# A change to a kernel

A Trainium2 kernel in raw Bass. Each change is traced through the code before it is run; then its result is given, and at the end why.

## The inputs

From the reference program:

~~~python
D_MODEL = 1024
BATCH = 1
SEQ = 512
DEPTH = 1
EPS = 1e-6
HG_HEADS = 8
HG_DK = 128
HG_DV = D_MODEL // HG_HEADS
HG_KW = HG_HEADS * HG_DK
HG_VW = HG_HEADS * HG_DV
HG_CHUNK = 32
CONV_WIDTH = D_MODEL
CONV_K = 31
IN_SIZES = (HG_KW, HG_KW, HG_VW, HG_VW, CONV_WIDTH, CONV_WIDTH, D_MODEL, D_MODEL)
IN_SPLITS = tuple(int(s) for s in np.cumsum(IN_SIZES)[:-1])
N_IN = sum(IN_SIZES)
PEER_HEADS = 8
PEER_NKEYS = 128
PEER_EXPERTS = PEER_NKEYS * PEER_NKEYS
PEER_DQ = 256
PEER_TOPK = 16
PEER_BLOCK = 128
DEPTH_2 = 2
N_MIXERS = 3
HEAD_DIM = 64
BLOCK = 128
D_FF = 4 * D_MODEL
A_HEADS = D_MODEL // HEAD_DIM
A_GROUPS = ((128, 1, 6), (512, 4, 5), (2048, 16, 5))
B_HEADS = D_MODEL // (2 * HEAD_DIM)
C_HEADS = D_MODEL // HEAD_DIM
C_KV_HEADS = 4
C_GROUP = C_HEADS // C_KV_HEADS
GRID_W = 64
ROPE_THETA = 10000.0
AXIS_ROPE_DIM = HEAD_DIM // 2
NUM_BUCKETS = 32
REL_MAX_DISTANCE = 1024
REL_BIAS_HEADS = A_HEADS
_drawn_inputs = setup_inputs
def setup_inputs(seed=0):
    out = dict(first_inputs(seed))
    for name, value in second_inputs(seed + 1).items():
        if name != "x":
            out[name + "_2"] = value
    return out
def setup_inputs(seed=0):
    import zlib
    import numpy as np
    out = dict(_drawn_inputs(seed))
    spreads = {}
    factors = {'ada_b': 2.876,
     'norm1_g': 6.731,
     'hg_norm_g': 8.0,
     'conv_b': 7.927,
     'conv_ln_g': 8.0,
     'conv_ln_b': 8.0,
     'norm2_g': 6.133,
     'norm_mix_g_2': 4.848,
     'norm_final_g_2': 8.237,
     'b_lambda_2': 4.903,
     'b_subln_g_2': 46.441,
     'norm_mlp_g_2': 3.424}
    for name, (base, spread) in spreads.items():
        noise = np.random.default_rng([zlib.crc32(name.encode()), seed]).standard_normal(out[name].shape)
        drawn = base * np.exp(spread * noise) if base else spread * noise
        out[name] = jnp.asarray(drawn.astype(out[name].dtype))
    for name, factor in factors.items():
        out[name] = (out[name] * factor).astype(out[name].dtype)
    return out
~~~

## The kernel

This version passes the check below. Parts that the changes do not touch are left out, as marked.

~~~python
from contextlib import ExitStack, contextmanager
import numpy as np
import concourse.bass as bass
from concourse import mybir
from concourse.alu_op_type import AluOpType as ALU
P = 128
T = 512
D = 1024
KT = D // P
TT = T // P
EPS = 1e-6
HEADS = 8
CONV_K = 31
LEVELS = (64, 32, 16, 8, 4, 2, 1)
PEER_HEADS, NKEYS, TOPK = 8, 128, 16
SLOTS = PEER_HEADS * TOPK
A_HEADS = 16
A_GROUPS = ((128, 1, 6), (512, 4, 5), (2048, 16, 5))
B_HEADS = 8
GROUPS = 16
PER_TILE = 7
LAMBDA_INIT = 0.8 - 0.6 * float(np.exp(-0.3))
NEG = -1.0e30
LOWEST = -3.0e38
# ... lines 25 to 35 stand in the diff
                  ("conv_b", 8), ("ln_g", 8), ("ln_b", 8), ("norm2", 8), ("final", 8), ("mix0", 8), ("mix1", 8),
                  ("mlp0", 8), ("mlp1", 8), ("final2", 8), ("subln", 1)):
    COLS[_name] = _n
    _n += _w
NCOLS = _n
RS_NORM = (0, 10, 11, 12, 13, 14, 23, 24)
RS_HEAD, RS_LN, RS_B = 1, 9, 15
SPLIT_NORM = {0: 0, 1: 1, 3: 2, 4: 3, 5: 4, 6: 5}
class Steps:
    def __init__(self, eng, sem):
        self.eng, self.sem, self.count, self.regs = eng, sem, 0, []
    def value(self):
        v = self.count
        for reg, per in self.regs:
            v = reg * per + v
        return v
    def mark(self, ins):
        ins.then_inc(self.sem, 1)
        self.count += 1
    def wait(self):
        self.eng.wait_ge(self.sem, self.value())
# ... lines 57 to 62 stand in the diff
        with self.eng.Fori(0, n) as i:
            self.regs.append((i, per))
            yield i
# ... lines 66 to 72 stand in the diff
    AX = mybir.AxisListType
    v_, s_, g_, t_ = nc.vector, nc.scalar, nc.gpsimd, nc.tensor
    ctx = ExitStack()
    with ctx:
# ... lines 77 to 83 left out
        def sem(name):
            return ctx.enter_context(nc.semaphore(name))
        ps = ctx.enter_context(nc.psum_tensor("ps", [P, 8, 512], F32))
        hT = sb("hT", [P, KT, T])
        BF16 = mybir.dt.bfloat16
        uT, uT_r = both("uT", [P, KT, T])
        ring, ring_r = both("ring", [P, RING, KT, P])
        high_w = sb("high_w", [P, RING, KT, P], F32R)
        sq, sq_r = both("sq", [P, KT, T])
        st = sb("st", [P, 4, T])
        ms, sr, rt, rstd = (st[:, n, :] for n in range(4))
        cc = sb("cc", [P, NCOLS])
        cst = sb("cst", [P, 2 * P])
        ones = sb("ones", [P, P])
        act_out = sb("act_out", [P, 1, T])
        rbs = sb("rbs", [35, 16])
        ada = sb("ada", [P, 48])
        small = sb("small", [P, 96])
# ... lines 102 to 107 left out
        sb("rest", [P, 27520 - 20000 - KT * T])
        ident, iota = cst[:, 0:P], cst[:, P:2 * P]
        def view(at, *shape):
            n = int(np.prod(shape))
            a = arena[:, at:at + n]
            if len(shape) == 1:
                return a
            names = "abcd"[:len(shape)]
            return a.rearrange("p (" + " ".join(names) + ") -> p " + " ".join(names),
                               **{names[k]: shape[k] for k in range(1, len(shape))})
        og, cv, sga, sgb = (view(4096 * n, KT, T) for n in range(4))
        og_r, cv_r, sga_r = parts[:3]
        at = 4096
# ... lines 121 to 127 stand in the diff
        lamt = view(25956, 64)
        qb = view(at, 2, T)
        kb = view(at + 1024, 2, T)
        vb = view(at + 2048, 2, TT, P)
        gb = view(at + 3072, 2, T)
# ... lines 133 to 145 left out
        sg = view(16384, 2, T)
        glu = view(16384 + 1024, T + 32)
        mu = view(16384 + 2048, T)
# ... lines 149 to 191 left out
        w_slot = [sem(f"w_slot{i}") for i in range(RING)]
        hi_ready, lo_ready = sem("hi_ready"), sem("lo_ready")
        gemm_done = sem("gemm_done")
        bank_free = [sem(f"bank_free{i}") for i in range(BANKS)]
        x_in, c_in, in_ready = sem("x_in"), sem("c_in"), sem("in_ready")
        dve_step, ones_set = sem("dve_step"), sem("ones_set")
# ... lines 198 to 203 stand in the diff
        f_ready, lf_ready, b_ready, ek_ready = sem("f_ready"), sem("lf_ready"), sem("b_ready"), sem("ek_ready")
        off_ready, off_done, soff_ready = sem("off_ready"), sem("off_done"), sem("soff_ready")
        d_ready, e_ready, x_ready = sem("d_ready"), sem("e_ready"), sem("x_ready")
        lvl_done, lvl_evac, v_free = sem("lvl_done"), sem("lvl_evac"), sem("v_free")
        o_copied, osq_ready, og_ready = sem("o_copied"), sem("osq_ready"), sem("og_ready")
        cv_ready, mean_done, xc_ready, cvn_ready, cvs_ready = (sem(n) for n in (
            "cv_ready", "mean_done", "xc_ready", "cvn_ready", "cvs_ready"))
        m_ready, lnsq_ready, upre = sem("m_ready"), sem("lnsq_ready"), sem("upre")
        shifted, x_high, warm = sem("shifted"), sem("x_high"), sem("warm")
        sc_done, sc_sb, ky_in = sem("sc_done"), sem("sc_sb"), sem("ky_in")
        gate_in, gate_exp, slot_ready, slot_tr = (sem(n) for n in (
            "gate_in", "gate_exp", "slot_ready", "slot_tr"))
        hot_ready, gmm_done, g_evac, g_out = (sem(n) for n in (
# ... lines 217 to 228 left out
        al_ready, alb_done, alb_sb = sem("al_ready"), sem("alb_done"), sem("alb_sb")
        bsq_ready = sem("bsq_ready")
        out_done, carried = sem("out_done"), sem("carried")
        block = ctx.enter_context(nc.Block())
        def col(name, k=0):
            return cc[:, COLS[name] + k:COLS[name] + k + 1]
        @block.sync
        def _(sp):
            for j in range(RING):
                sp.dma_start(ring[:, j], panels[j]).then_inc(w_slot[j], 16)
            with sp.Fori(0, 8 * Q_END // RING - 1) as i:
# ... lines 240 to 246 stand in the diff
        def _(pe):
            not_split = [8 * Q_HEADS]
            def start_panel(q8, j, split, unit=8):
                if unit == 4:
                    pe.wait_ge(lo_ready, q8 * 4 + (j + 1 - not_split[0]))
                    pe.wait_ge(bank_free[j], q8 * 1 + 0)
                    return
                if split:
                    pe.wait_ge(lo_ready, q8 * 8 + (j + 1 - not_split[0]))
                else:
                    pe.wait_ge(w_slot[j % RING], q8 * 32 + 16 * (j // RING + 1))
                if not (isinstance(q8, int) and q8 * 2 + j // BANKS == 0):
                    pe.wait_ge(bank_free[j % BANKS], q8 * 2 + j // BANKS)
            def panel(q8, j, x, n=T, unit=8, ready=None):
                split = isinstance(x, tuple)
                start_panel(q8, j, split, unit)
                out = ps[:, j % BANKS, 0:n]
                for k in range(KT):
                    if ready:
                        pe.wait_ge(ready[0], ready[1] + k + 1)
                    if split:
                        wh, wl = (w[:, j % RING, k, :] for w in (high_w, ring_r))
                        xh, xl = (part[:, k, :] for part in x)
                        t_.matmul(out, wh, xh, start=(k == 0), stop=False)
                        t_.matmul(out, wh, xl, start=False, stop=False)
                        last = t_.matmul(out, wl, xh, start=False, stop=(k == KT - 1))
                    else:
                        last = t_.matmul(out, ring[:, j % RING, k, :], x[:, k, 0:n], start=(k == 0), stop=(k == KT - 1))
                last.then_inc(gemm_done, 1)
            def panel_tok(q8, j, x):
                start_panel(q8, j, True)
                for tt in range(TT):
                    out = ps[:, j % BANKS, tt * P:(tt + 1) * P]
                    for k in range(KT):
# ... lines 281 to 284 left out
                        last = t_.matmul(out, xh, wl, start=False, stop=(k == KT - 1))
                last.then_inc(gemm_done, 1)
            def stat(idx, tiles, ready, at):
                if idx:
                    pe.wait_ge(rs_ms, idx)
                for k, tile in enumerate(tiles):
                    pe.wait_ge(ready, at + k + 1)
# ... lines 292 to 298 stand in the diff
                pe.wait_ge(sq_ready, KT * r + k + 1)
                ins = t_.matmul(ps[:, 4, :], ones[:], sq[:, k, :], start=(k == 0), stop=(k == KT - 1))
                if k == KT - 1:
                    ins.then_inc(stat_done, 1)
# ... lines 303 to 309 left out
            for tab in range(2):
                for half in range(2):
                    last = t_.matmul(ps[0:16, 4 + 2 * tab + half, :], rbs[:], ohs[:, tab, half * 512:half * 512 + 512],
                                     start=True, stop=True)
            last.then_inc(tab_done, 1)
# ... lines 315 to 325 stand in the diff
                pe.wait_ge(off_ready, h * 1 + 1)
                t_.matmul(ps[:, 5, 0:P], koff[:, 0, :], qoff[:, 0, :], start=True, stop=True)
                t_.matmul(ps[:, 5, P:2 * P], koff[:, 2, :], qoff[:, 3, :], start=True, stop=True).then_inc(off_done, 1)
                t_.matmul(ps[:, 6, 0:2 * P], koff[:, 3, :], qoff[:, 1:3, :], start=True, stop=True)
                t_.matmul(ps[:, 6, 2 * P:4 * P], koff[:, 1, :], qoff[:, 1:3, :], start=True, stop=True).then_inc(off_done, 1)
            def head_level(h, hh, n):
                bank = 7 if n % 2 == 0 else 5
# ... lines 333 to 338 left out
                for tt in range(TT):
# ... lines 340 to 343 left out
                    last = t_.matmul(ps[:, bank, tt * P:(tt + 1) * P], a, b, start=True, stop=True)
                last.then_inc(lvl_done, 1)
            PAIRS = {(0, 1): 0, (2, 3): 1, (0, 2): 2, (0, 3): 3, (1, 2): 4, (1, 3): 5}
            def head_pv(h, hh):
                pe.wait_ge(soff_ready, h * 2 + 2)
                pe.wait_ge(lvl_evac, h * 8 + 9)
                for j in range(TT):
                    for i in range(j + 1):
                        S = sd[:, hh, j, :] if i == j else soff[:, hh, PAIRS[i, j], :]
                        last = t_.matmul(ps[:, 6, j * P:(j + 1) * P], vb[:, hh, i, :], S, start=(i == 0), stop=(i == j))
                last.then_inc(v_free, 1)
            def head_stat(h):
                pe.wait_ge(rs_ms, h * 1 + RS_HEAD)
                pe.wait_ge(osq_ready, h * 1 + 1)
                t_.matmul(ps[:, 4, :], ones[:], osq[:], start=True, stop=True).then_inc(stat_done, 1)
            def head_gemm(q8, j0, n, ready=None):
                if n == 2:
# ... lines 361 to 381 stand in the diff
            for n in range(4):
                head_gemm(Q_HEADS, 0, n, None if n else normed(0))
# ... lines 384 to 400 stand in the diff
            gates_panel(Q_GATES, 1)
# ... lines 402 to 421 stand in the diff
                    stat(RS_LN, [sq[:, k, :] for k in range(KT)], lnsq_ready, 0)
                panel(Q_WA, j, (uT_r, og_r), ready=None if j else (in_ready, 0))
            for j in range(KT):
                panel(Q_WB, j, (cvh, cv_r), ready=None if j else (in_ready, KT))
# ... lines 426 to 431 left out
            for b in range(BANKS):
                pe.wait_ge(bank_free[b], 2 * (Q_WQ + 2))
            pe.wait_ge(ky_in, 16)
            for hp in range(16):
                if hp >= 4:
                    pe.wait_ge(sc_sb, hp - 3)
                for tt in range(TT):
                    last = t_.matmul(ps[:, hp % 4, tt * P:(tt + 1) * P], qpeer[:, hp, tt * P:(tt + 1) * P], ky[:, hp, :],
# ... lines 440 to 442 left out
            for tt in range(TT):
# ... lines 444 to 447 left out
                for n in range(3):
                    last = t_.transpose(ps[:, 4, n * P:(n + 1) * P], slot[:, n, :], ident)
# ... lines 450 to 593 left out
        def _(act):
# ... lines 595 to 598 left out
            def taken(q8, j):
                act.wait_ge(gemm_done, q8 * 8 + (j + 1))
            def high(q8, j):
                if isinstance(q8, int) and 8 * q8 + j >= 8 * Q_END:
                    return
                act.wait_ge(w_slot[j % RING], q8 * 32 + 16 * (j // RING + 1))
                s_.activation(high_w[:, j % RING], ring[:, j % RING], ACT.Copy).then_inc(hi_ready, 1)
            def root(idx, n):
                s_.activation(small[:, 94:95], ones[:, 0:1], ACT.Sqrt).then_inc(warm, 1)
                act.wait_ge(warm, n + 1)
                act.wait_ge(rs_ms, idx + 1)
                s_.activation(sr[:], ms[:], ACT.Sqrt).then_inc(rs_sqrt, 1)
            def square(r, k):
                if k == 0:
                    if r:
                        act.wait_ge(stat_done, RS_NORM[r])
# ... lines 615 to 621 stand in the diff
            def last_before(r, q):
                for j in range(KT):
                    taken(q, j)
                    high(q, j + 3)
# ... lines 626 to 633 left out
            def high_x(r):
                n = KT * SPLIT_NORM[r]
                if r < 2:
                    for k in range(KT):
                        act.wait_ge(upre, n + k + 1)
                        s_.activation(sq[:, k, :], sq[:, k, :], ACT.Identity,
                                      bias=ada[:, 24 * r + k:24 * r + k + 1]).then_inc(shifted, 1)
                for k in range(KT):
# ... lines 642 to 645 left out
                    s_.activation(uT_r[:, k, :], sq[:, k, :], ACT.Copy).then_inc(x_high, 1)
            act.wait_ge(ones_set, 1)
            act.wait_ge(c_in, 16 * 6)
            s_.activation(small[:, 0:8], cc[:, COLS["c"]:COLS["c"] + 8], ACT.Silu).then_inc(silu_c, 1)
# ... lines 650 to 652 left out
            act.wait_ge(tab_sb, 4)
            act.dma_start(btab.rearrange("s h x -> h s x"), gtab).then_inc(tab_dram, 16)
# ... lines 655 to 665 stand in the diff
                taken(Q_HEADS, j)
                high(Q_HEADS, 4 + j)
# ... lines 668 to 671 left out
                act.wait_ge(o_copied, t * 1 + 2)
                s_.activation(osq[:], ob[:], ACT.Square).then_inc(osq_ready, 1)
# ... lines 674 to 679 stand in the diff
                act.wait_ge(f_ready, h * 1 + 1)
                act.wait_ge(og_ready, h * 1 + 1)
                s_.activation(eb[:], ps[:, 0, :], ACT.Exp, scale=-1.0).then_inc(bank_free[0], 1)
                taken(q8, j0 + 1)
                s_.activation(qb[:, hh, :], ps[:, 1, :], ACT.Copy).then_inc(bank_free[1], 1)
                taken(q8, j0 + 2)
# ... lines 686 to 694 stand in the diff
                s_.activation(eq[:, P:T], bb[:, P:T], ACT.Exp)
                for n in range(3):
                    s_.activation(ek[:, n * P:(n + 1) * P], bb[:, n * P:(n + 1) * P], ACT.Exp, scale=-1.0,
                                  bias=bb[:, n * P + P - 1:n * P + P])
                s_.activation(small[:, 40:42], bb[:, 2 * P - 1:3 * P:P], ACT.Exp).then_inc(ek_ready, 1)
                for n in range(7):
                    if n == 1 and before:
                        head_out(h + (-1))
                    if n == 2:
                        act.wait_ge(off_done, h * 2 + 1)
                        s_.activation(soff[:, hh, 0:2, :], ps[:, 5, 0:2 * P].rearrange("p (a b) -> p a b", a=2), ACT.Copy).then_inc(soff_ready, 1)
# ... lines 706 to 711 stand in the diff
                    s_.activation(db[:, n % 2, :], db[:, n % 2, :], ACT.Exp).then_inc(e_ready, 1)
                if ahead >= 2:
# ... lines 714 to 754 stand in the diff
                s_.activation(sq[:, k, :], cv[:, k, :], ACT.Square).then_inc(lnsq_ready, 1)
                if k in (3, 5, 7):
                    taken(Q_WA, (k - 3) // 2)
                    high(Q_WA, (k - 3) // 2 + 3)
# ... lines 759 to 997 left out
        def _(ve):
            S = Steps(ve, dve_step)
            def taken(q8, j):
                ve.wait_ge(gemm_done, q8 * 8 + (j + 1))
            def evacuated(q8, j):
                ve.wait_ge(bank_free[j % BANKS], q8 * 2 + (j // BANKS + 1))
# ... lines 1004 to 1012 left out
            def rsqrt(idx, width, bank=4):
                ve.wait_ge(stat_done, idx * 1 + 1)
                v_.tensor_scalar(ms[:], ps[:, bank, :], 1.0 / width, EPS, ALU.mult, ALU.add).then_inc(rs_ms, 1)
                newton(idx)
# ... lines 1017 to 1043 left out
            for n in range(2):
                S.done(v_.tensor_tensor_reduce(out=lamt[:], in0=lam[:, 2 * n, :], in1=lam[:, 2 * n + 1, :], scale=1.0, scalar=0.0,
                                               op0=ALU.mult, op1=ALU.add, accum_out=lamc[:, n:n + 1]))
            v_.tensor_scalar(subc[:], col("subln"), 1.0 - LAMBDA_INIT, None, ALU.mult).then_inc(lb_sem, 1)
            def gain_of(r):
# ... lines 1049 to 1057 stand in the diff
            def seg(x, L):
                y = x.rearrange("p (s w) -> p s w", w=2 * L)
                n = T // (2 * L)
                return y[:, :, 0:L], y[:, :, L:2 * L], y[:, :, L - 1:L].broadcast_to([P, n, L])
            def head_mean(t):
                ve.wait_ge(stat_done, t * 1 + (RS_HEAD + 1))
                v_.tensor_scalar(ms[:], ps[:, 4, :], 1.0 / P, EPS, ALU.mult, ALU.add).then_inc(rs_ms, 1)
            def head_gate(t, hh):
                newton(t + RS_HEAD)
                ve.wait_ge(o_copied, t * 1 + 2)
                S.done(v_.scalar_tensor_tensor(out=osc, in0=ob[:], scalar=cc[:, t + COLS["hgn"]:t + COLS["hgn"] + 1] if isinstance(t, int)
                                               else cc[:, bass.ds(t * 1 + COLS["hgn"], 1)], in1=rstd[:],
# ... lines 1070 to 1076 stand in the diff
                S.done(v_.reciprocal(fb[:], eb[:]))
                v_.tensor_scalar(fb[:], fb[:], small[:, bass.ds(h * 1 + 16, 1)], small[:, bass.ds(h * 1 + 8, 1)],
                                 ALU.mult, ALU.add).then_inc(f_ready, 1)
                ve.wait_ge(f_ready, h * 1 + 2)
                S.done(v_.tensor_scalar(kb[:, hh, :], fb[:], -1.0, 1.0, ALU.mult, ALU.add))
                ve.wait_ge(lf_ready, h * 1 + 1)
                for n in range(TT):
                    ins = v_.tensor_tensor_scan(out=bb[:, n * P:(n + 1) * P], data0=ones[:], data1=lf[:, n * P:(n + 1) * P],
                                                initial=0.0, op0=ALU.mult, op1=ALU.add)
                ins.then_inc(b_ready, 1)
                ve.wait_ge(b_ready, h * 1 + 1)
                def differences(n):
                    l, r, m = seg(bb, LEVELS[n])
                    dl, dr, _ = seg(db[:, n % 2, :], LEVELS[n])
# ... lines 1091 to 1096 stand in the diff
                S.mark(v_.tensor_tensor(qoff[:, 0:2, :], q[:, P:3 * P].rearrange("p (a b) -> p a b", a=2), eq[:, P:3 * P].rearrange("p (a b) -> p a b", a=2), ALU.mult))
                S.mark(v_.tensor_tensor(qoff[:, 3, :], q[:, 3 * P:], eq[:, 3 * P:], ALU.mult))
                S.done(v_.tensor_tensor(koff[:, 0:3, :], k[:, 0:3 * P].rearrange("p (a b) -> p a b", a=3), ek[:, 0:3 * P].rearrange("p (a b) -> p a b", a=3), ALU.mult))
                v_.tensor_scalar(qoff[:, 2, :], qoff[:, 3, :], small[:, 41:42], None, ALU.mult)
                v_.tensor_scalar(koff[:, 3, :], koff[:, 0, :], small[:, 40:41], None, ALU.mult).then_inc(off_ready, 1)
                for n in range(7):
# ... lines 1103 to 1112 left out
                    ql, qr, _ = seg(q, LEVELS[n])
                    kl, kr, _ = seg(k, LEVELS[n])
# ... lines 1115 to 1120 stand in the diff
                    if n:
                        ve.wait_ge(lvl_evac, h * 8 + (n + 1))
                    bank = 7 if n % 2 == 0 else 5
# ... lines 1124 to 1165 stand in the diff
                taken(Q_WA, j)
                v_.tensor_tensor(sga[:, j, :], sga[:, j, :], ps[:, j % BANKS, :], ALU.mult).then_inc(bank_free[j % BANKS], 1)
            rsqrt(RS_LN, D)
            for k in range(KT):
                v_.scalar_tensor_tensor(out=cv[:, k, :], in0=cv[:, k, :], scalar=col("ln_g", k), in1=rstd[:],
                                        op0=ALU.mult, op1=ALU.mult).then_inc(cvn_ready, 1)
                if k % 2:
                    j = 4 + k // 2
                    taken(Q_WA, j)
                    v_.tensor_tensor(sga[:, j, :], sga[:, j, :], ps[:, j % BANKS, :], ALU.mult).then_inc(bank_free[j % BANKS], 1)
            for k in range(KT):
                ve.wait_ge(cvs_ready, k + 1)
                split_to(cvh[:, k, :], cv_r[:, k, :], cv[:, k, :]).then_inc(in_ready, 1)
# ... lines 1179 to 1184 left out
            def residual(q8, j, gain=None):
                taken(q8, j)
                if gain is not None:
                    ins = v_.scalar_tensor_tensor(out=hT[:, j, :], in0=ps[:, j % BANKS, :], scalar=ada[:, gain + j:gain + j + 1],
                                                  in1=hT[:, j, :], op0=ALU.mult, op1=ALU.add)
                else:
                    ins = v_.tensor_tensor(hT[:, j, :], ps[:, j % BANKS, :], hT[:, j, :], ALU.add)
# ... lines 1192 to 1392 left out
            norm(6, lambda k: col("mlp1", k))
            hidden(2, Q_MLP_B, 4)
            norm(7, lambda k: col("final2", k))
        @block.gpsimd
# ... lines 1397 to 1402 stand in the diff
                po.sem_inc(s, 16)
            with po.Fori(0, N_SPLIT // RING) as i:
                for j in range(RING):
                    po.wait_ge(hi_ready, i * RING + (j + 1))
                    g_.tensor_tensor(ring_r[:, j], ring[:, j], high_w[:, j], ALU.subtract).then_inc(lo_ready, 1)
def lay_out(inputs):
    f = {k: np.asarray(v) for k, v in inputs.items()}
    def pan(w):
        K, N = w.shape
        return w.reshape(K // D, KT, P, N // P, P).transpose(0, 3, 2, 1, 4)
    def hidden(up, down, groups):
        up = up.reshape(groups, 8, P, KT, P)
        out = [up[0]]
        for g in range(groups):
            if g + 1 < groups:
# ... lines 1418 to 1430 stand in the diff
    seq += [*up, *down]
    for s, (qkv, wo) in enumerate((("a_w_qkv_2", "a_w_o_2"), ("b_w_qkv_2", "b_w_o_2"))):
        seq += [pan(f[qkv][0])[0], pan(f[wo][0])[0]]
        seq += hidden(pan(f["mlp_w_in_2"][s])[0], pan(f["mlp_w_out_2"][s]), 4)
    panels = np.concatenate(seq, 0)
# ... lines 1436 to 1439 left out
    cols = np.concatenate([
# ... lines 1441 to 1444 left out
    consts = np.concatenate([np.eye(P, dtype=np.float32), np.tile(np.arange(P, dtype=np.float32), (P, 1))], 1)
    s_, t_ = np.arange(P)[:, None], np.arange(P)[None, :]
    masks = [((s_ // (2 * L) == t_ // (2 * L)) & (s_ % (2 * L) < L) & (t_ % (2 * L) >= L)) for L in LEVELS] + [s_ == t_]
    lmask = np.stack(masks, 1).astype(np.uint32)
    keysT = f["peer_keys"][0].reshape(16, NKEYS, P).transpose(2, 0, 1)
    rel = np.arange(1024) - 511
# ... lines 1451 to 1454 left out
    oh = np.zeros((35, 2, 1024), np.float32)
# ... lines 1456 to 1458 left out
    for g, (win, dil, nh) in enumerate(A_GROUPS):
        side = win // (2 * dil)
        oh[32 + g, 0] = np.where((n <= side * dil) & (n % dil == 0), 0.0, NEG)
        member[g, h0:h0 + nh] = 1.0
        h0 += nh
    return {
# ... lines 1465 to 1470 stand in the diff
    from concourse.bass_utils import run_bass_kernel_spmd
    nc = bacc.Bacc("TRN2", target_bir_lowering=False, num_devices=1)
    arrays, args = {}, []
    for name, a in lay_out(inputs).items():
        arrays[name] = np.ascontiguousarray(a)
        args.append(nc.dram_tensor(name, a.shape, mybir.dt.from_np(a.dtype), kind="ExternalInput").ap())
    F32 = mybir.dt.float32
    outT = nc.dram_tensor("outT", [P, KT, T], F32, kind="ExternalOutput").ap()
    gdram = nc.dram_tensor("gdram", [TT, NKEYS, P, P], F32, kind="Internal").ap()
    btab = nc.dram_tensor("btab", [2, A_HEADS, 1024], F32, kind="Internal").ap()
    strips_dram = nc.dram_tensor("strips_dram", [2 * A_HEADS, P, STRIP], F32, kind="Internal").ap()
    adram = nc.dram_tensor("adram", [8 * GROUPS, P, T], F32, kind="Internal").ap()
# ... lines 1483 to 1486 left out
~~~

## The check

Each version is built for the chip and then run in the instruction-level simulator with its race detector on. The run must end, and the outputs must be finite and agree with the reference within bounds. A version can fail by a data race, a semaphore race, a deadlock, NaN or inf, wrong values, a read of memory that it has not written, or a refusal by the build. The simulator fills memory that was never written with NaN and refuses most reads of bytes that still belong to an earlier tile.

## Change 1, to the kernel above

~~~diff
--- before.py
+++ after.py
@@ -25,11 +25,10 @@
 STRIP = T + (TT - 1) * P
 RING = 4
 BANKS = 4
-Q_ADA1, Q_HEADS, Q_GATES, Q_WA, Q_WB, Q_WOUT, Q_WQ, Q_PEER = 0, 2, 6, 14, 15, 16, 17, 19
-Q_QKV_A, Q_WO_A, Q_MLP_A = 51, 54, 55
-Q_QKV_B, Q_WO_B, Q_MLP_B, Q_END = 63, 66, 67, 75
-WHOLE = 8 * (Q_WA - Q_GATES)
-N_SPLIT = 8 * (Q_END - Q_HEADS) - WHOLE
+Q_ADA1, Q_HEADS, Q_GATES, Q_WA, Q_WB, Q_WOUT, Q_WQ, Q_PEER = 0, 2, 6, 10, 11, 12, 13, 15
+Q_QKV_A, Q_WO_A, Q_MLP_A = 47, 50, 51
+Q_QKV_B, Q_WO_B, Q_MLP_B, Q_END = 59, 62, 63, 71
+N_SPLIT = 8 * (Q_END - Q_HEADS)
 COLS = {}
 _n = 0
 for _name, _w in (("c", 8), ("ada_b", 48), ("norm1", 8), ("lb0", 8), ("lb1", 8), ("hgn", 8), ("conv_w", 8 * CONV_K),
@@ -57,6 +56,11 @@
     def done(self, ins):
         self.mark(ins)
         self.wait()
+    def wait_but_last(self):
+        v = self.count - 1
+        for reg, per in self.regs:
+            v = reg * per + v
+        self.eng.wait_ge(self.sem, v)
     @contextmanager
     def loop(self, n, per):
         at = self.count
@@ -66,7 +70,7 @@
             self.regs.pop()
         assert self.count - at == per, (self.count - at, per)
         self.count = at + n * per
-def build(nc, panels, xT, cols, consts, lmask, keysT, oh, rel, blam, outT, gdram, adram, btab, strips_dram):
+def build(nc, panels, xT, cols, consts, lmask, keysT, oh, rel, blam, ada_rest, outT, gdram, adram, btab, strips_dram):
     F32 = mybir.dt.float32
     U32 = mybir.dt.uint32
     ACT = mybir.ActivationFunctionType
@@ -121,7 +125,10 @@
         ohs = arena[0:35, 20000:22048].rearrange("p (a b) -> p a b", a=2)
         gtab = arena[0:16, 23000:25048].rearrange("p (a b) -> p a b", a=2)
         lm = arena[:, 18944:19968].bitcast(U32).rearrange("p (a b) -> p a b", a=8)
-        osc = view(25100, T)
+        osc = view(25120, T)
+        ada_front = view(4096, 2, 1024)
+        ada_in_buf = [view(24096, 1, 1024), view(26020, 1, 1024)]
+        ada_sum = [sq[:, 7, :], act_out[:, 0, :]]
         ulo = part_x
         cvh = part_x
         lam = view(25700, 4, 64)
@@ -198,6 +205,8 @@
         sq_ready, u_ready = sem("sq_ready"), sem("u_ready")
         stat_done, rs_ms, rs_sqrt = sem("stat_done"), sem("rs_ms"), sem("rs_sqrt")
         silu_c = sem("silu_c")
+        ada_in = [sem(f"ada_in{i}") for i in range(2)]
+        ada_used, ada_done, ada_evac = sem("ada_used"), sem("ada_done"), sem("ada_evac")
         strips_out = sem("strips_out")
         tab_done, tab_sb, tab_dram = sem("tab_done"), sem("tab_sb"), sem("tab_dram")
         lb_sem = sem("lb_sem")
@@ -240,7 +249,7 @@
                 for j in range(RING):
                     sp.wait_ge(gemm_done, i * RING + (j + 1))
                     sp.dma_start(ring[:, j], panels[i * RING + (RING + j)]).then_inc(w_slot[j], 16)
-            sp.wait_ge(u_ready, 72)
+            sp.wait_ge(u_ready, 64)
             sp.dma_start(outT, sq[:]).then_inc(out_done, 16)
             sp.wait_ge(out_done, 16)
         @block.tensor
@@ -292,7 +301,7 @@
                     last = t_.matmul(ps[:, 4, :], ones[:], tile, start=(k == 0), stop=(k == len(tiles) - 1))
                 last.then_inc(stat_done, 1)
             def normed(r):
-                return u_ready, KT * (r + (1 if r else 0))
+                return u_ready, KT * r
             def square_sum(r, k):
                 if k == 0 and r:
                     pe.wait_ge(rs_ms, RS_NORM[r])
@@ -315,11 +324,18 @@
             pe.wait_ge(tab_sb, 1)
             pe.wait_ge(ones_set, 1)
             stat(0, [sq[:, k, :] for k in range(KT)], sq_ready, 0)
-            pe.wait_ge(silu_c, 1)
-            cvec = small[:, 0:8].unsqueeze(2)
-            for j in range(16):
-                panel(j // 8, j % 8, cvec, 1)
             pe.wait_ge(tab_sb, 4)
+            def ada_columns(bank, sums):
+                for o in range(8):
+                    last = t_.matmul(ps[:, bank, o:o + 1], sums(o), ones[:, 0:1], start=True, stop=True)
+                last.then_inc(ada_done, 1)
+            for s in range(2):
+                pe.wait_ge(gemm_done, 8 * s + 8)
+                ada_columns(5 + s, lambda o: ada_front[:, s, o * P:(o + 1) * P])
+            def ada_set(h):
+                pe.wait_ge(ada_used, h * 4)
+                pe.wait_ge(rs_ms, h * 1 + (RS_HEAD - 1))
+                ada_columns(4, lambda o: ada_sum[o // 4][:, (o % 4) * P:(o % 4 + 1) * P])
             def head_off(h):
                 pe.wait_ge(lvl_evac, h * 8 + 1)
                 pe.wait_ge(o_copied, h * 1 + 1)
@@ -361,21 +377,22 @@
                     panel_tok(q8, j0 + 2, (uT_r, ulo))
                 else:
                     panel(q8, j0 + n, (uT_r, ulo), ready=ready)
-            def head_step(h, hh, q8n, jn, nxt=True, before=True):
-                if nxt:
-                    head_gemm(q8n, jn, 0)
-                    head_gemm(q8n, jn, 1)
+            def head_step(h, hh, q8n, jn, before=True, adas=None):
+                if hh == 0 and before:
+                    ada_set(h)
+                head_gemm(q8n, jn, 0)
+                head_gemm(q8n, jn, 1)
                 head_off(h)
                 head_level(h, hh, 0)
+                if hh == 0 and before:
+                    pe.wait_ge(ada_evac, adas)
                 if before:
                     head_stat(h - 1 if isinstance(h, int) else h + (-1))
                 head_level(h, hh, 1)
-                if nxt:
-                    head_gemm(q8n, jn, 2)
+                head_gemm(q8n, jn, 2)
                 for n in (2, 3, 4):
                     head_level(h, hh, n)
-                if nxt:
-                    head_gemm(q8n, jn, 3)
+                head_gemm(q8n, jn, 3)
                 for n in (5, 6, 7):
                     head_level(h, hh, n)
                 head_pv(h, hh)
@@ -384,17 +401,13 @@
             head_step(0, 0, Q_HEADS, 4, before=False)
             with pe.Fori(0, HEADS // 2 - 1) as i:
                 head_step(i * 2 + 1, 1, i + (Q_HEADS + 1), 0)
-                head_step(i * 2 + 2, 0, i + (Q_HEADS + 1), 4)
+                head_step(i * 2 + 2, 0, i + (Q_HEADS + 1), 4, adas=i * 1 + 3)
             def gates_panel(q8, j):
-                if j in (0, 1, 3, 5):
-                    panel(q8, j, uT)
-                else:
-                    panel(q8, j, cvec, 1)
+                panel(q8, j, (uT_r, ulo))
             head_off(7)
             head_level(7, 1, 0)
             head_stat(6)
             head_level(7, 1, 1)
-            pe.wait_ge(u_ready, 2 * KT)
             gates_panel(Q_GATES, 0)
             for n in (2, 3, 4):
                 head_level(7, 1, n)
@@ -402,20 +415,21 @@
             for n in (5, 6, 7):
                 head_level(7, 1, n)
             head_pv(7, 1)
+            ada_set(8)
             gates_panel(Q_GATES, 2)
+            pe.wait_ge(ada_evac, 6)
+            head_stat(7)
             gates_panel(Q_GATES, 3)
-            head_stat(7)
-            not_split[0] += WHOLE
-            with pe.Fori(0, KT - 1) as i:
+            with pe.Fori(0, KT // 2 - 1) as i:
                 for j in range(4, 8):
                     gates_panel(i + Q_GATES, j)
                 for j in range(4):
                     gates_panel(i + (Q_GATES + 1), j)
             for j in range(4, 8):
-                gates_panel(Q_GATES + KT - 1, j)
+                gates_panel(Q_GATES + KT // 2 - 1, j)
             for k in range(KT):
                 pe.wait_ge(cv_ready, k + 1)
-                last = t_.matmul(ps[:, 5, :], ones[:], cv[:, k, :], start=(k == 0), stop=(k == KT - 1))
+                last = t_.matmul(ps[:, 6, :], ones[:], cv[:, k, :], start=(k == 0), stop=(k == KT - 1))
             last.then_inc(mean_done, 1)
             for j in range(KT):
                 if j == 4:
@@ -615,7 +629,7 @@
                     else:
                         act.wait_ge(x_in, 16)
                 if r == 3:
-                    act.wait_ge(u_ready, KT * 3 + k + 1)
+                    act.wait_ge(u_ready, KT * 2 + k + 1)
                 elif r:
                     act.wait_ge(bank_free[k % BANKS], 2 * LAST[r] + k // BANKS + 1)
                 s_.activation(sq[:, k, :], hT[:, k, :], ACT.Square).then_inc(sq_ready, 1)
@@ -655,11 +669,8 @@
             act.wait_ge(lb_sem, 1)
             s_.activation(lbt[:, 0:16], lbt[:, 0:16], ACT.Exp).then_inc(lb_sem, 1)
             norm(0)
-            for n in range(16):
-                taken(n // 8, n % 8)
-                s_.activation(ada[:, n:n + 1], ps[:, n % BANKS, 0:1], ACT.Identity, bias=col("ada_b", n)).then_inc(bank_free[n % BANKS], 1)
-                if n >= 13:
-                    high(Q_HEADS, n - 13)
+            for j in range(3):
+                high(Q_HEADS, j)
             high_x(0)
             high(Q_HEADS, 3)
             for j in range(2):
@@ -674,6 +685,11 @@
             def head_root(t):
                 act.wait_ge(rs_ms, t * 1 + (RS_HEAD + 1))
                 s_.activation(sr[:], ms[:], ACT.Sqrt).then_inc(rs_sqrt, 1)
+            def ada_load(h, n):
+                if not (isinstance(h, int) and h * 4 + n < 2):
+                    act.wait_ge(ada_used, h * 4 + (n - 1))
+                at = ada_rest[4 * h + n:4 * h + n + 1] if isinstance(h, int) else ada_rest[bass.ds(h * 4 + n, 1)]
+                act.dma_start(ada_in_buf[n % 2], at.rearrange("n p t -> p n t")).then_inc(ada_in[n % 2], 16)
             def head(h, hh, q8, ahead, before=True):
                 j0 = 4 * hh
                 taken(q8, j0)
@@ -686,9 +702,8 @@
                 s_.activation(vb[:, hh], ps[:, 2, :].rearrange("p (a b) -> p a b", a=TT), ACT.Copy).then_inc(bank_free[2], 1)
                 taken(q8, j0 + 3)
                 s_.activation(gb[:, hh, :], ps[:, 3, :], ACT.Silu).then_inc(bank_free[3], 1)
-                if ahead >= 1:
-                    for j in (2, 3):
-                        high(q8, j0 + 4 + j)
+                for j in (2, 3)[:ahead]:
+                    high(q8, j0 + 4 + j)
                 act.wait_ge(f_ready, h * 1 + 2)
                 s_.activation(lf[:], fb[:], ACT.Ln).then_inc(lf_ready, 1)
                 act.wait_ge(b_ready, h * 1 + 1)
@@ -706,6 +721,9 @@
                     if n == 3:
                         act.wait_ge(off_done, h * 2 + 2)
                         s_.activation(soff[:, hh, 2:6, :], ps[:, 6, :].rearrange("p (a b) -> p a b", a=4), ACT.Copy).then_inc(soff_ready, 1)
+                    if n == 3:
+                        ada_load(h, 2)
+                        ada_load(h, 3)
                     if n == 4 and before:
                         head_root(h + (-1))
                     act.wait_ge(d_ready, h * 7 + (n + 1))
@@ -714,41 +732,43 @@
                     for j in (0, 1):
                         taken(q8, j0 + 4 + j)
                         high(q8, j0 + 8 + j)
+                if not (isinstance(h, int) and h == HEADS - 1):
+                    ada_load(h, 4)
+                    ada_load(h, 5)
             def make_strips(c):
                 act.dma_start(strips_dram[8 * c:8 * c + 8],
                               bass.AP(tensor=btab.tensor, offset=8 * 1024 * c + P - 1, ap=[[1024, 8], [-1, P], [1, STRIP]]))\
                    .then_inc(strips_out, 16)
-            head(0, 0, Q_HEADS, 3, before=False)
             act.wait_ge(tab_dram, 16)
+            ada_load(0, 0)
+            ada_load(0, 1)
+            head(0, 0, Q_HEADS, 2, before=False)
             make_strips(0)
             with act.Fori(0, HEADS // 2 - 2) as i:
                 head(i * 2 + 1, 1, i + Q_HEADS, 2)
                 head(i * 2 + 2, 0, i + (Q_HEADS + 1), 2)
             head(5, 1, Q_HEADS + 2, 2)
             make_strips(1)
-            head(6, 0, Q_HEADS + 3, 1)
+            head(6, 0, Q_HEADS + 3, 2)
             make_strips(2)
-            head(7, 1, Q_HEADS + 3, 0)
+            head(7, 1, Q_HEADS + 3, 1)
             make_strips(3)
             head_out(7)
             head_root(7)
-            with act.Fori(0, KT) as i:
+            with act.Fori(0, KT // 2) as i:
                 q8 = i + Q_GATES
-                taken(q8, 0)
-                act.wait_ge(bank_free[1], q8 * 2)
-                s_.activation(sg[:, 0, :], ps[:, 0, :], ACT.Sigmoid).then_inc(bank_free[0], 1)
-                n = 0
-                for j in range(2, 8):
-                    taken(q8, j)
-                    if j in (3, 5):
-                        dst = sga if j == 3 else sgb
-                        s_.activation(dst[:, bass.ds(i, 1), :], ps[:, j % BANKS, :], ACT.Sigmoid).then_inc(bank_free[j % BANKS], 1)
-                    else:
-                        s_.activation(ada[:, bass.ds(i * 4 + (16 + n), 1)], ps[:, j % BANKS, 0:1], ACT.Identity,
-                                      bias=cc[:, bass.ds(i * 4 + (COLS["ada_b"] + 16 + n), 1)]).then_inc(bank_free[j % BANKS], 1)
-                        n += 1
-            for j in range(3):
-                high(Q_WA, j)
+                for par in range(2):
+                    j0 = 4 * par
+                    taken(q8, j0)
+                    act.wait_ge(bank_free[1], q8 * 2 + par)
+                    s_.activation(sg[:, 0, :], ps[:, 0, :], ACT.Sigmoid).then_inc(bank_free[0], 1)
+                    high(q8, j0 + 3)
+                    taken(q8, j0 + 1)
+                    high(q8, j0 + 4)
+                    for j, dst in ((2, sga), (3, sgb)):
+                        taken(q8, j0 + j)
+                        s_.activation(dst[:, bass.ds(i * 2 + par, 1), :], ps[:, j, :], ACT.Sigmoid).then_inc(bank_free[j], 1)
+                        high(q8, j0 + j + 3)
             act.wait_ge(stat_done, RS_LN)
             for k in range(KT):
                 act.wait_ge(xc_ready, k + 1)
@@ -1049,9 +1069,30 @@
                 name = "norm1" if r == 0 else "norm2"
                 S.done(v_.tensor_scalar(small[:, 48:56], ada[:, 24 * r + 8:24 * r + 16], 1.0, None, ALU.add))
                 S.done(v_.tensor_tensor(small[:, 24 + 8 * r:32 + 8 * r], small[:, 48:56], cc[:, COLS[name]:COLS[name] + 8], ALU.mult))
-            rsqrt(0, D)
-            for j in range(4):
-                evacuated(1, 4 + j)
+            def ada_bias(first):
+                return cc[:, COLS["ada_b"] + first:COLS["ada_b"] + first + 8] if isinstance(first, int) \
+                    else cc[:, bass.ds(first + COLS["ada_b"], 8)]
+            def ada_out(nth, bank):
+                ve.wait_ge(ada_done, nth * 1 + 1)
+                to = ada[:, 8 * nth:8 * nth + 8] if isinstance(nth, int) else ada[:, bass.ds(nth * 8, 8)]
+                v_.tensor_tensor(to, ps[:, bank, 0:8], ada_bias(nth * 8), ALU.add).then_inc(ada_evac, 1)
+            ve.wait_ge(silu_c, 1)
+            for n in range(16):
+                s, k = n // 8, n % 8
+                ve.wait_ge(w_slot[n % RING], 16 * (n // RING + 1))
+                rows = ring[:, n % RING].rearrange("p a b -> p (a b)")
+                if k == 0:
+                    ins = v_.tensor_scalar(ada_front[:, s, :], rows, small[:, 0:1], None, ALU.mult)
+                else:
+                    ve.wait_ge(gemm_done, n)
+                    ins = v_.scalar_tensor_tensor(out=ada_front[:, s, :], in0=rows, scalar=small[:, k:k + 1], in1=ada_front[:, s, :],
+                                                  op0=ALU.mult, op1=ALU.add)
+                ins.then_inc(gemm_done, 1)
+                if n == 11:
+                    rsqrt(0, D)
+            for s in range(2):
+                ada_out(s, 5 + s)
+            ve.wait_ge(ada_evac, 2)
             gain_of(0)
             ve.wait_ge(tab_dram, 16)
             norm(0, lambda k: small[:, 24 + k:25 + k])
@@ -1070,7 +1111,20 @@
                                                op0=ALU.mult, op1=ALU.mult))
                 to = og[:, t:t + 1, :] if isinstance(t, int) else og[:, bass.ds(t, 1), :]
                 v_.tensor_tensor(to, osc.unsqueeze(1), gb[:, hh, :].unsqueeze(1), ALU.mult).then_inc(og_ready, 1)
-            def head(h, hh, q8, before=True):
+            def ada_add(h, hh, n):
+                ve.wait_ge(ada_in[n % 2], h * 32 + 16 * (n // 2 + 1))
+                k = 4 * hh + n
+                for half in range(2):
+                    part = ada_in_buf[n % 2][:, 0, T * half:T * half + T]
+                    if k == 0:
+                        ins = v_.tensor_scalar(ada_sum[half], part, small[:, 0:1], None, ALU.mult)
+                    else:
+                        if half == 0:
+                            ve.wait_ge(ada_used, h * 4 + n)
+                        ins = v_.scalar_tensor_tensor(out=ada_sum[half], in0=part, scalar=small[:, k:k + 1], in1=ada_sum[half],
+                                                      op0=ALU.mult, op1=ALU.add)
+                ins.then_inc(ada_used, 1)
+            def head(h, hh, q8, before=True, sets=None):
                 j0 = 4 * hh
                 evacuated(q8, j0)
                 S.done(v_.tensor_scalar(eb[:], eb[:], 1.0, None, ALU.add))
@@ -1091,6 +1145,10 @@
                     v_.tensor_tensor(dl, m, l, ALU.subtract)
                     v_.tensor_tensor(dr, r, m, ALU.subtract).then_inc(d_ready, 1)
                 differences(0)
+                if hh == 0 and before:
+                    ada_out(sets, 4)
+                for n in range(2):
+                    ada_add(h, hh, n)
                 ve.wait_ge(ek_ready, h * 1 + 1)
                 evacuated(q8, j0 + 1)
                 q, k = qb[:, hh, :], kb[:, hh, :]
@@ -1115,6 +1173,9 @@
                     xl, xr, _ = seg(sq[:, n, :], LEVELS[n])
                     v_.tensor_tensor(xl, dl, kl, ALU.mult)
                     v_.tensor_tensor(xr, dr, qr, ALU.mult).then_inc(x_ready, 1)
+                    if n == 4:
+                        for c in (2, 3):
+                            ada_add(h, hh, c)
                 ve.wait_ge(v_free, h * 1 + 1)
                 for n in range(8):
                     ve.wait_ge(lvl_done, h * 8 + (n + 1))
@@ -1124,42 +1185,48 @@
                     carry_waits()
                     v_.copy_predicated(sd[:, hh], lm[:, n, :].unsqueeze(1).broadcast_to([P, TT, P]),
                                        ps[:, bank, :].rearrange("p (a b) -> p a b", a=TT)).then_inc(lvl_evac, 1)
+            ve.wait_ge(u_ready, KT)
             head(0, 0, Q_HEADS, before=False)
             with S.loop(HEADS // 2 - 2, 24) as i:
                 head(i * 2 + 1, 1, i + Q_HEADS)
-                head(i * 2 + 2, 0, i + (Q_HEADS + 1))
+                head(i * 2 + 2, 0, i + (Q_HEADS + 1), sets=i + 2)
             head(5, 1, Q_HEADS + 2)
-            head(6, 0, Q_HEADS + 3)
-            taken(Q_HEADS + 3, 7)
-            for k in range(KT):
-                v_.tensor_tensor(uT[:, k, :], uT_r[:, k, :], ulo[:, k, :], ALU.add).then_inc(u_ready, 1)
+            head(6, 0, Q_HEADS + 3, sets=4)
             head(7, 1, Q_HEADS + 3)
+            ada_out(5, 4)
             head_mean(7)
             head_gate(7, 1)
             PAD = CONV_K - 1
             S.done(v_.memset(glu[:, 0:PAD], 0.0))
-            with S.loop(KT, CONV_K - 1) as i:
+            with S.loop(KT // 2, 2 * CONV_K) as i:
                 q8 = i + Q_GATES
-                taken(q8, 1)
-                evacuated(q8, 0)
-                v_.tensor_tensor(glu[:, PAD:PAD + T], ps[:, 1, :], sg[:, 0, :], ALU.mult).then_inc(bank_free[1], 1)
-                ve.wait_ge(bank_free[1], q8 * 2 + 1)
-                c = cv[:, bass.ds(i, 1), :]
-                def tap(n):
-                    return cc[:, bass.ds(i * CONV_K + (COLS["conv_w"] + n), 1)]
-                S.done(v_.tensor_scalar(c, glu[:, 0:T].unsqueeze(1), tap(0), cc[:, bass.ds(i * 1 + COLS["conv_b"], 1)], ALU.mult, ALU.add))
-                for n in range(1, CONV_K):
-                    ins = v_.scalar_tensor_tensor(out=c, in0=glu[:, n:n + T].unsqueeze(1), scalar=tap(n), in1=c, op0=ALU.mult, op1=ALU.add)
-                    if n < CONV_K - 1:
-                        S.done(ins)
-                    else:
-                        ins.then_inc(cv_ready, 1)
-                        ve.wait_ge(cv_ready, i * 1 + 1)
-            taken(Q_GATES + 7, 7)
+                for par in range(2):
+                    j0 = 4 * par
+                    k1 = i * 2 + par
+                    taken(q8, j0 + 1)
+                    evacuated(q8, j0)
+                    v_.tensor_tensor(glu[:, PAD:PAD + T], ps[:, 1, :], sg[:, 0, :], ALU.mult).then_inc(bank_free[1], 1)
+                    ve.wait_ge(bank_free[1], q8 * 2 + (par + 1))
+                    def tap(n):
+                        return cc[:, bass.ds(k1 * CONV_K + (COLS["conv_w"] + n), 1)]
+                    acc = [ps[:, 5, :], ps[:, 7, :]]
+                    S.mark(v_.tensor_scalar(acc[0], glu[:, 0:T], tap(0), cc[:, bass.ds(k1 * 1 + COLS["conv_b"], 1)], ALU.mult, ALU.add))
+                    S.mark(v_.tensor_scalar(acc[1], glu[:, 1:1 + T], tap(1), None, ALU.mult))
+                    for n in range(2, CONV_K):
+                        S.wait_but_last()
+                        if n < CONV_K - 1:
+                            S.mark(v_.scalar_tensor_tensor(out=acc[n % 2], in0=glu[:, n:n + T], scalar=tap(n), in1=acc[n % 2],
+                                                           op0=ALU.mult, op1=ALU.add))
+                    c = cv[:, bass.ds(k1, 1), :]
+                    S.done(v_.scalar_tensor_tensor(out=c, in0=glu[:, PAD:PAD + T].unsqueeze(1), scalar=tap(PAD), in1=ps[:, 5:6, :],
+                                                   op0=ALU.mult, op1=ALU.add))
+                    v_.tensor_tensor(c, c, ps[:, 7:8, :], ALU.add).then_inc(cv_ready, 1)
+                    ve.wait_ge(cv_ready, k1 * 1 + 1)
+            taken(Q_GATES + 3, 7)
             for k in range(KT):
                 split_to(uT_r[:, k, :], og_r[:, k, :], og[:, k, :]).then_inc(in_ready, 1)
             ve.wait_ge(mean_done, 1)
-            S.done(v_.tensor_scalar(mu[:], ps[:, 5, :], 1.0 / D, None, ALU.mult))
+            S.done(v_.tensor_scalar(mu[:], ps[:, 6, :], 1.0 / D, None, ALU.mult))
             for k in range(KT):
                 v_.tensor_tensor(cv[:, k, :], cv[:, k, :], mu[:], ALU.subtract).then_inc(xc_ready, 1)
             for j in range(4):
@@ -1397,6 +1464,8 @@
         def _(po):
             for s in (v_free, og_ready, gmm_done, g_evac, att[0]["pt_ready"], att[1]["pt_ready"], att[0]["o_ready"]):
                 po.sem_inc(s, 2)
+            for s in bank_free:
+                po.sem_inc(s, 4)
             for s in (f_ready, lvl_evac, o_copied, att[1]["o_ready"]):
                 po.sem_inc(s, 1)
             for s in (g_out, a_out):
@@ -1418,13 +1487,12 @@
                 out.append(up[g + 1])
             out.append(down[g])
         return out
-    ada = pan(f["ada_w"][0])[0]
+    ada = np.asarray(f["ada_w"][0]).reshape(KT, P, 6, 1024).transpose(2, 0, 1, 3).reshape(48, P, 1024)
     z = pan(f["w_in"][0])[0].reshape(8, 8, P, KT, P)
     zq, zf, zi, zg, zca, zcb, zga, zgb = z
-    seq = [ada[0:16]]
+    seq = [ada[0:16].reshape(16, P, KT, P)]
     seq.append(np.stack([zf, zq, zi, zg], 1).reshape(32, P, KT, P))
-    rest = ada[16:48].reshape(8, 4, P, KT, P)
-    seq.append(np.stack([zcb, zca, rest[:, 0], zga, rest[:, 1], zgb, rest[:, 2], rest[:, 3]], 1).reshape(64, P, KT, P))
+    seq.append(np.stack([zcb, zca, zga, zgb], 1).reshape(32, P, KT, P))
     seq += [pan(f["w_a"][0])[0], pan(f["w_b"][0])[0], pan(f["w_out"][0])[0], pan(f["peer_wq"][0])[0]]
     up = f["peer_u"][0].reshape(NKEYS, P, KT, P).transpose(0, 3, 2, 1)
     up, down = (w.reshape(16, 8, P, KT, P) for w in (up, pan(f["peer_v"][0])))
@@ -1465,6 +1533,7 @@
         "panels": panels, "xT": f["x"][0].T.reshape(KT, P, T).transpose(1, 0, 2), "cols": cols, "consts": consts,
         "lmask": lmask, "keysT": keysT, "oh": oh, "rel": np.concatenate([f["rel_bias_2"], member], 0),
         "blam": np.broadcast_to(f["b_lambda_2"].reshape(1, 4, 64), (P, 4, 64)),
+        "ada_rest": ada[16:48],
     }
 def kernel(**inputs):
     import concourse.bacc as bacc
~~~

### Trace

1. The diff, in order.
   - Constants: gates shrink from 64 to 32 panels, Q_WA..Q_END shift by 4, `N_SPLIT = 8 * (Q_END - Q_HEADS)`.
   - `wait_but_last` is added, and `build` gains `ada_rest`.
   - Arena: `osc` moves to 25120; `ada_front`, `ada_in_buf` and `ada_sum` (`sq[:, 7]`, `act_out`) are new.
   - Semaphores `ada_in`, `ada_used`, `ada_done`, `ada_evac` are new; the final `u_ready` goes from 72 to 64.
   - PE: 16 ada panels become `ada_columns` in banks 5, 6 and 4. Gates become split panels, and the mean moves to bank 6.
   - ACT: `ada_load` DMAs, new `high` scheduling, new gates loop.
   - DVE: products for ada, `ada_add`, `ada_out`; the convolution accumulates in banks 5 and 7; the `uT` rebuild goes.
   - Pool: `bank_free` +4. Host layout: row-wise `ada`, gates stacked by four.

2. Counts. Q_HEADS+4=6, gates 32/8=4 gives Q_WA=10, then 11, 12, 13, 15; PEER takes 32 to 47; Q_END=71. Split panels are 8*69=552, so Pool runs 138 trips. `not_split` stays 16, so the first head panel waits `lo_ready` 1. Consistent.

3. Does `gemm_done` with two producers race? DVE adds 16 in queue order, and sync reloads a slot after each. PE waits `gemm_done` 8, then 16, before its first panel increments to 17. Every value has one possible source. DVE at n=4 waits `w_slot[0]` 32, loaded after `gemm_done` 1. The RAW on `ada_front` is covered by `ve.wait_ge(gemm_done, n)`; n=8 starts the other half. Closed.

4. Can `bank_free` +4 be met by another increment? The first PE panel waits `q8 * 2`=4, which only Pool can supply; ACT's increments need that panel finished. `evacuated(2, 0)` wants 5. The removed 16 panels gave exactly 4 per bank. Closed.

5. Startup cycle? ACT `norm(0)` needs `rs_ms`, issued at n==11 on DVE. That waits on PE's stat, placed before `tab_sb` 4 and `ada_columns`. ACT then does `high(Q_HEADS, 0)`, which waits `w_slot[0]` 80, reloaded after DVE's 13th increment. Banks 5 and 6 held table results; PE waits `tab_sb` 4. `gain_of(0)` follows `ada_evac` 2. No cycle.

6. Ada values. Host rows are [set, k, P, 1024]; `ada[0:16]` fills panels of [P, 1024], and row 8*set+k is scaled by `small[:, k]`. `ada_columns` contracts partitions with ones, giving column 128*o+m at `ada[:, 8*set+o]`, the old layout. Each matmul starts a single-matmul group; the Trainium skill's PSUM page says a starting matmul clears bits over the bank, not data, so earlier columns survive.

7. Buffers. `gtab` spans 23000..25048 and `ada_in_buf[0]` 24096..25120. ACT waits `tab_dram` 16 before the first load. `osc` is 25120..25632, `lam` 25700..25956, `lamt` to 26020, `ada_in_buf[1]` 26020..27044, below 27520. The other head views are left out. `ada_front` at 4096..6144 covers `qb`/`kb`, rewritten only after head panels, which follow PE's reads of it; the Trainium skill's TensorE page states matmuls complete in program order.

8. Loads. `ada_load(h, n)` waits `4h+n-1` of `ada_used`: the previous use of that buffer. h=0,n=2 waits 1; h=3,n=4 waits 15. `ada_add` waits `32h+16*(n//2+1)`: h=0,n=0 is 16, h=3,n=3 is 128, the eighth load of buffer 1. Last row 4*7+3=31 of 32. Could ACT block? `ada_load(h, 2)` needs `ada_add(h, 0)`, before DVE waits on `ek_ready`; `ada_load(h, 4)` and `(h, 5)` need DVE's n==4 block, whose inputs ACT has already issued by the end of its head. Closed.

9. `ada_sum`. Its levels neighbour writes `sq[:, n]` for n 0..6, not 7. Before head 0 DVE waits `u_ready` 8, behind the split that read `sq`. At h=2 the overwrite with k==0 has no `ada_used` wait. But `ada_out(sets, 4)` precedes it and waits `ada_done` 3, after PE's reads. For k>0 the wait covers the previous pair. Closed.

10. Bank 4. `ada_set(2)` waits `ada_used` 8 and `rs_ms` 2, which head_mean(0) supplies. Then PE waits `ada_evac` 3 (i=0), 4, 5 before `head_stat`. `sets` is 2, 3, 4. For the last, `ada_set(8)` waits `rs_ms` 8, and `ada_evac` 6 precedes `head_stat(7)`, matching `ada_out(5, 4)` before `head_mean(7)`. Ordered on both sides.

11. `high` order. head(6) with 2 issues gates 0 and 1; head(7) with 1 issues gate 2 only. ACT then needs `rs_ms` from head 7 before `high(.., 3)`. PE puts `head_stat(7)` after panel 2 and before panel 3, so no cycle. The loop issues 3..10; i=3 ends with Q_WA's 2, and later code continues with 3. The high-half slot is always free: panel j+3 reuses the slot of panel j-1, already taken.

12. Gates. `bank_free[1]` waits are 12, then 13 for par=1; the 13th is DVE's `glu` multiply, guarding `sg`. `evacuated(q8, 4)` wants 14 on bank 0. PE covers 6:0..3, three trips, then 9:4..7. The layout order zcb, zca, zga, zgb matches banks 0..3. `uT_r` and `ulo` are overwritten only after `taken(Q_GATES + 3, 7)`, so the split operands stay live.

13. Convolution. Steps per channel: 2 + 28 (n=2..29) + 1 = 31, two per trip is 62, equal to `2 * CONV_K`. At n=2 the wait is for tap 0; at n=3 for tap 1; at n=30 for n=28, and the following instruction reads bank 5. `S.done` then covers n=29 before bank 7 is read. Each instruction has at most one PSUM input and fp32 output, legal on VectorE. Does PE touch banks 5 or 7 then? It uses 0..3 until the mean, now in bank 6. Bank 6's last reader, the head 7 copy, precedes `head_gate(7)` by `o_copied` and so `cv_ready`. Closed.

14. `u_ready`. Eight increments vanish; `normed` becomes 8r, the r==3 wait becomes 16+k+1, the end 64. Any other wait would be in lines left out. Later readers of `ada` on ACT and DVE follow `ada_evac` 6 through `head_stat(7)` and `stat_done`. `ada_rest` is last in the dictionary, after `blam`; the call is left out.

15. Nothing found breaks. The riskiest new access is the overwrite of `ada_sum` at k==0 after PE's read, closed by `ve.wait_ge(ada_done, nth * 1 + 1)`. Residual doubt is in unseen arena views and unseen `u_ready` users. The forecast is a pass.

Verdict before the run: it passes the check (chance of passing: 82 in 100).

### Result

The version passed the check. It also gave the right result on a Trainium2 chip.

## Why change 1 passed

A near version deadlocked:

~~~text
DeadlockException: Deadlock detected!
simulate(): machine quiescent with 13 timeline(s) still parked — deadlock:
  Core 0: DVE waits for PE, PE waits for PL, PL waits for ACT, ACT waits for DVE.
  The program has branches, so an instruction said to be still to come may never run.
  Core 0: DVE is stuck at I-16678 (TensorScalarPtr, kernel.py:1105): stat_done (Sem118) is 8 and must be >= 9. PE I-1380 (Matmult, kernel.py:374) would add 1, but comes 26 instructions after I-1352, where PE is stuck; 12 more instructions would add to it.
  Core 0: PE is stuck at I-1352 (EventSemaphore, just before kernel.py:279): lo_ready (Sem105) is 35 and must be >= 36. PL I-20929 (TensorTensor, kernel.py:1476
~~~

From that version to this one:

~~~diff
--- before.py
+++ after.py
@@ -418,7 +418,7 @@
             ada_set(8)
             gates_panel(Q_GATES, 2)
-            gates_panel(Q_GATES, 3)
             pe.wait_ge(ada_evac, 6)
             head_stat(7)
+            gates_panel(Q_GATES, 3)
             with pe.Fori(0, KT // 2 - 1) as i:
                 for j in range(4, 8):
@@ -430,5 +430,5 @@
             for k in range(KT):
                 pe.wait_ge(cv_ready, k + 1)
-                last = t_.matmul(ps[:, 5, :], ones[:], cv[:, k, :], start=(k == 0), stop=(k == KT - 1))
+                last = t_.matmul(ps[:, 6, :], ones[:], cv[:, k, :], start=(k == 0), stop=(k == KT - 1))
             last.then_inc(mean_done, 1)
             for j in range(KT):
@@ -1227,5 +1227,5 @@
                 split_to(uT_r[:, k, :], og_r[:, k, :], og[:, k, :]).then_inc(in_ready, 1)
             ve.wait_ge(mean_done, 1)
-            S.done(v_.tensor_scalar(mu[:], ps[:, 5, :], 1.0 / D, None, ALU.mult))
+            S.done(v_.tensor_scalar(mu[:], ps[:, 6, :], 1.0 / D, None, ALU.mult))
             for k in range(KT):
                 v_.tensor_tensor(cv[:, k, :], cv[:, k, :], mu[:], ALU.subtract).then_inc(xc_ready, 1)
~~~

The tightest place is the end of the last head. `head(7, 1, Q_HEADS + 3, 1)` makes ACT issue the high part of gate panel 2 only. Panel 3's is the first `high` of the gates loop, behind `head_root(7)`. That waits for `rs_ms` 9 from DVE's `head_mean(7)`, which waits for `stat_done` 9 from PE's `head_stat(7)`.

The passing code issues `head_stat(7)` before `gates_panel(Q_GATES, 3)`, so the chain starts without panel 3. The near version had them reversed. Panel 3 needs `lo_ready` 6*8+4-16 = 36, and the message shows PE stuck at 35 of 36. It also shows DVE at `stat_done` 8 of 9, with the missing increment 26 instructions behind PE's stop. The printed message ends before it names Pool's and ACT's waits; by the code these are likely `hi_ready` 36 and `rs_ms` 9. The rule comes from code and message: an in-order queue must not wait on something that needs its own later instruction.

The near version also put the mean sum in bank 5, which DVE uses as `acc[0]`. PE's wait for `cv_ready` k+1 leaves later channels still accumulating there, so the mean could overwrite or collide with them (not run: the deadlock comes first). Bank 6 avoids this in the passing version.

The trace in hindsight. Step 11 decided it: gate 2 is the last high part before ACT needs `rs_ms`, and `head_stat(7)` stands between panels 2 and 3. Step 13 closed the other changed place by asking whether PE touches banks 5 or 7 and finding the mean in bank 6. Step 15 ranked the `ada_sum` overwrite as riskiest, though the near run points to step 11's order. Steps 7, 13 and 14 leaned on left-out lines for the arena views, the copy from bank 6, other `u_ready` users and the call. The simulator pass settles these for the simulator, and the separate chip run gave the right result.

To carry over. When weight preparation on one engine is moved behind a statistic that the matmul queue produces, find the last panel prepared before that wait and check that the statistic's matmul is issued before the next panel. If scratch moves into a PSUM bank, also check that no sum starts there while later passes still use it.
